# A change to a kernel

A Trainium2 kernel in raw Bass. Each change is traced through the code before it is run; then its result is given, and at the end why.

## The inputs

From the reference program:

~~~python
D_MODEL = 1024
BATCH = 1
SEQ = 2048
DEPTH = 1
EXPAND = 2
D_MIX = EXPAND * D_MODEL
D_CONV = D_MIX // 2
D_GMLP = D_MIX - D_CONV
CONV_GROUPS = 8
CONV_GROUP_DIM = D_CONV // CONV_GROUPS
GMLP_HEADS = 8
GMLP_HEAD_DIM = D_GMLP // GMLP_HEADS
CONV_WIDTH = 31
CONV_HALF = CONV_WIDTH // 2
CHUNK = 128
EPS = 1e-6
D_IN = 3 * D_CONV + 3 * D_GMLP
SPLITS = (D_CONV, 2 * D_CONV, 3 * D_CONV, 3 * D_CONV + D_GMLP, 3 * D_CONV + 2 * D_GMLP)
_first_inputs = first_inputs
_narrow_inputs = first_inputs
D_MIX_2 = D_MODEL
HYENA_WIDTH = D_MIX_2 // 2
POOL_WIDTH = D_MIX_2 - HYENA_WIDTH
HYENA_ORDER = 2
N_DIRECTIONS = 2
SHORT_CONV = 3
FILTER_EMB = 33
FILTER_BANDS = (FILTER_EMB - 1) // 2
FILTER_HIDDEN = 64
FAST_DECAY_PCT = 0.3
SLOW_DECAY_PCT = 1.5
DECAY_TARGET = 1e-2
POOL_WINDOWS = (2, 4, 8, 16)
POOL_GROUP = POOL_WIDTH // len(POOL_WINDOWS)
HYENA_IN = (HYENA_ORDER + 1) * HYENA_WIDTH
PROJ_WIDTH = HYENA_IN + HYENA_WIDTH + 2 * POOL_WIDTH
GRID_W = 64
ATT_HEADS = 8
def setup_inputs(seed=0):
    out = dict(first_inputs(seed))
    for name, value in second_inputs(seed + 1).items():
        if name != "x":
            out[name + "_2"] = value
    for name, value in third_inputs(seed + 2).items():
        if name != "x":
            out[name + "_3"] = value
    return out
def setup_inputs(seed=0):
    import zlib
    import numpy as np
    out = dict(_drawn_inputs(seed))
    spreads = {}
    factors = {'b_out_3': 8.0}
    for name, (base, spread) in spreads.items():
        noise = np.random.default_rng([zlib.crc32(name.encode()), seed]).standard_normal(out[name].shape)
        drawn = base * np.exp(spread * noise) if base else spread * noise
        out[name] = __import__('jax').numpy.asarray(drawn.astype(out[name].dtype))
    for name, factor in factors.items():
        out[name] = (out[name] * factor).astype(out[name].dtype)
    return out
~~~

## The kernel

This version passes the check below. Parts that the changes do not touch are left out, as marked.

~~~python
import math
from contextlib import ExitStack
import numpy as np
import concourse.bass as bass
from concourse import mybir
F32 = mybir.dt.float32
F32R = mybir.dt.float32r
ACT = mybir.ActivationFunctionType
ALU = mybir.AluOpType
AXX = mybir.AxisListType.X
S_LEN = 2048
D = 1024
# ... lines 13 to 20 left out
    def up(self, ev):
        self.n[0] += self.step
        if self.c.counting:
            assert ev not in self.at, ev
            self.at[ev] = self.n[0]
        assert self.at[ev] == self.n[0], ev
        return self.sem, self.step
# ... lines 28 to 34 left out
    def wait_ge(self, sem, value):
        return self
    def then_inc(self, sem, value):
        return self
# ... lines 39 to 45 left out
        self.c, self.banks = c, banks
        self.restart()
        self.bank, self.before = {}, {}
# ... lines 49 to 53 left out
        self.before[key] = self.held.get(b)
# ... lines 55 to 59 left out
def make_context(nc, ctx, A):
    c = K()
    c.nc, c.A, c.counting = nc, A, True
# ... lines 63 to 70 left out
    def dsig(name, on=None):
        return sig(name, on, 16)
    c.sig, c.dsig = sig, dsig
# ... lines 74 to 78 left out
    c.banks = Banks(c, c.P)
# ... lines 80 to 85 left out
    def view(name, off, *dims, r=False):
        n = 1
        for d in dims:
            n *= d
        assert off + n <= c.NF, (name, off, dims)
        v = nc.alloc_sbuf_tensor_at(name, [128, n], F32R if r else F32, offset=base + 4 * off, align_bytes=4)[:, :]
        if len(dims) == 2:
            return v.rearrange("p (a b) -> p a b", b=dims[1])
        if len(dims) == 3:
            return v.rearrange("p (a b c) -> p a b c", b=dims[1], c=dims[2])
        return v
    c.view = view
    c.ident = view("ident", take(128), 128)
    c.ones = view("ones", take(128), 128)
# ... lines 100 to 103 left out
    c.R0 = 1330
    c.R1 = c.R0 + 16384
    c.R2 = c.R0 + 32768
    c.HH = [view(f"hh{tb}", c.R0 + 8192 * tb, 8, 512, r=True) for tb in range(4)]
# ... lines 108 to 110 left out
    c.Y = nc.dram_tensor("y_tiles", (16, 128, S_LEN), F32, kind="Internal").ap()
    c.GD = nc.dram_tensor("g_tiles", (24, 128, S_LEN), F32, kind="Internal").ap()
    c.const_ld, c.const_ms = dsig("const_ld"), sig("const_ms")
    c.by_act, c.by_dve = sig("bank_read_by_act"), sig("bank_read_by_dve")
    c.w_raw = [dsig(f"w_raw{i}") for i in range(2)]
    c.w_hi, c.w_lo = sig("w_hi"), sig("w_lo")
    c.proj = sig("proj_done")
    c.ht_hi, c.ht_lo_dve, c.ht_lo_pool = sig("ht_hi"), sig("ht_lo_dve"), sig("ht_lo_pool")
    c.rows_tr = sig("rows_turned")
# ... lines 120 to 123 left out
    return c.by_act[key] if key in c.by_act.at else c.by_dve[key]
def take_bank(e, c, key, banks=None):
    banks = banks or c.banks
    p = banks.take(key)
    before = banks.before[key]
    if before is not None:
        e.wait_ge(*emptied(c, before))
    return p
def row(A, name):
    a = A[name]
    return a[0, :] if len(a.shape) == 2 else a
class Stream:
# ... lines 136 to 138 left out
        self.H = c.view(f"wsplit_{blk}", off + 2048, ring, 2048, r=True)
# ... lines 140 to 156 left out
    def high(self, e, n):
        c = self.c
        e.wait_ge(*c.w_raw[n % 2][self.blk, n])
        e.activation(self.H[:, n % self.ring, 0:1024], self.raw[:, n % 2, :], ACT.Copy).then_inc(*c.w_hi.up((self.blk, n)))
    def low(self, e, n):
        c = self.c
        e.wait_ge(*c.w_hi[self.blk, n])
        e.tensor_tensor(self.H[:, n % self.ring, 1024:2048], self.raw[:, n % 2, :], self.H[:, n % self.ring, 0:1024],
                        ALU.subtract).then_inc(*c.w_lo.up((self.blk, n)))
# ... lines 166 to 173 left out
    def rows(self, e, out, n, i):
        c, s = self.c, n % self.ring
        tb, j = i // 4, (i % 4) * 128
# ... lines 177 to 184 left out
def out_half(e, c, p, KT, yh, yl, WO, h, before=None):
# ... lines 186 to 193 left out
def rsqrt(e, c, out, in_, scale, chain, ev):
    e.activation(out, in_, ACT.Ln, scale=scale, bias=c.eps[:in_.shape[0], :]).then_inc(*chain.up((ev, 0)))
    e.wait_ge(*chain[ev, 0])
    return e.activation(out, out, ACT.Exp, scale=-0.5).then_inc(*chain.up((ev, 1)))
def transform_constants():
# ... lines 199 to 217 left out
    wa = np.zeros((128, 2, 128))
# ... lines 219 to 228 left out
    for b in range(32):
        for q in range(2):
            j = 2 * b + q
            re, im = slice(64 * q, 64 * q + 32), slice(64 * q + 32, 64 * q + 64)
            if j:
                th = TWO_PI * ((n2 * (j + 128 * k2)) % 4096) / 4096
                cs, sn = np.cos(th), np.sin(th)
# ... lines 236 to 246 left out
            for v in range(1, 32):
                f = 128 * v if v < 16 else 64 + 128 * (v - 16)
                row, cc = (re, 0) if v < 16 else (im, 1)
# ... lines 250 to 260 left out
    L = S_LEN
# ... lines 262 to 268 left out
    tb = np.stack([2048 - n - 32 * i for n in range(32)])
# ... lines 270 to 324 left out
def b1_layout(c):
    L = c.b1 = K()
    R0, R2, view, take = c.R0, c.R2, c.view, c.take
# ... lines 328 to 342 stand in the diff
    o = R2 + 10240
    L.AP = [view("conv_in0", o, 2080), view("conv_in1", o + 2080, 2080)]
    L.CV = view("conv_acc", o + 4160, 2048)
    L.sgt = view("b1_sig", o + 6208, 2, 512)
    L.ost = view("b1_ost", o + 7232, 2, 512)
    L.bst = view("v_stats", take(384), 16, 24)
    L.mv, L.rs = view("v_mv", take(32), 16, 2), view("v_rs", take(16), 16)
    L.s2 = view("x1_ss", take(32), 2, 16)
    L.WO = view("wo1", R0, 16, 2048, r=True)
    L.woraw = view("wo1_raw", R2 + 12288, 4, 1024)
    L.LD = view("o1_ld", R2, 4, 1024)
    L.BT, L.wsT = view("sg_bias", R2 + 4096, 8, 128), view("w_s_t", R2 + 5120, 8, 128)
    L.fg, L.gate = view("final_g", R2 + 6144, 1024), view("gate_b", R2 + 7168, 1024)
    p = [R2 + 8192, R2 + 12288]
    L.yh = [view(f"o1_yh{q}", p[q], 2, 1024, r=True) for q in range(2)]
    L.yl = [view(f"o1_yl{q}", p[q] + 2048, 2, 1024, r=True) for q in range(2)]
    L.sq = [view(f"o1_sq{q}", p[q] + 1024, 1024) for q in range(2)]
    L.red = [view(f"o1_red{q}", p[q] + 3072, 256) for q in range(2)]
    L.mu = [view(f"o1_mu{q}", p[q] + 3328, 128) for q in range(2)]
    L.rsd = [view(f"o1_rsd{q}", p[q] + 3456, 128) for q in range(2)]
    L.X, L.CB = view("o1_x", R2 + 16384, 1024), [L.LD[:, 0, :], view("o1_conv", R2 + 17408, 1024)]
    L.T = [view(f"o1_t{q}", p[q], 1024) for q in range(2)]
    L.sq0 = view("o1_sq_first", p[0] + 2048, 1024)
    L.GR = c.nc.dram_tensor("gate_row", (1024,), F32, kind="Internal").ap()
    L.VR = c.nc.dram_tensor("v_rows", (S_LEN, D), F32, kind="Internal").ap()
    L.slots, n = [], 0
    for ch in range(8):
        L.slots += [("w", n), ("w", n + 1)]
        for tb in range(4):
# ... lines 372 to 376 left out
        for tb in range(4):
# ... lines 378 to 383 left out
    L.conv, jobs = {}, []
    for at, s in enumerate(L.slots):
        many = {"glu": 4, "a": 4, "gate": 4, "bg": 2, "u": 2, "v": 6, "conv": 62}.get(s[0], 0)
        L.conv[at], jobs = jobs[:many], jobs[many:]
        if s[0] == "conv":
            jobs = [(s[1], h, j) for h in range(2) for j in range(31)]
    L.conv_rest = jobs
    L.ostr, L.sgr, L.sg_user = {}, {}, {}
# ... lines 392 to 399 left out
    L.ost_at = {n: s for s, n in L.ostr.items()}
    sig, dsig = c.sig, c.dsig
    L.par_zero, L.par_ld, L.par_tr = sig("par_zero"), dsig("par_ld"), sig("par_turned")
    L.x_ld = [dsig(f"x_ld{q}") for q in range(4)]
    L.ost_out = [dsig(f"b1_out{q}", L.x_ld[q]) for q in range(2)]
    L.wa_ld = [dsig(f"w_ada_ld{q}") for q in range(2)]
    L.brow_ld = dsig("gate_bias_ld")
    L.stat, L.scaled = sig("b1_row_stats"), sig("b1_rows_scaled")
    L.ada, L.ms_done = sig("ada_done"), sig("ada_shift_scale")
    L.gate_st = dsig("gate_row_st")
# ... lines 410 to 415 stand in the diff
    c.wo_ld, c.wo_hi, c.wo_lo_dve, c.wo_lo_pool = L.wo_ld, L.wo_hi, L.wo_lo_dve, L.wo_lo_pool
    L.mv_done, L.o_ld, L.c_ld = sig("v_mean_var"), [dsig(f"o1_ld{q}") for q in range(4)], dsig("o1_const_ld")
    L.o_act, L.o_dve, L.o_pool, L.o_pe = sig("o1_act"), sig("o1_dve"), sig("o1_pool"), sig("o1_pe")
    L.cv_ld = [L.o_ld[0], dsig("o1_conv_ld", L.brow_ld)]
    L.xin, L.x1_st = dsig("o1_x_ld"), dsig("x1_st")
def b1_sp(e, c):
    L, A = c.b1, c.A
# ... lines 423 to 437 stand in the diff
                e.wait_ge(*L.conv_step[ch, h, 30])
                e.dma_start(c.Y[ch][:, h * 1024:(h + 1) * 1024], L.CV[:, h * 1024:(h + 1) * 1024]) \
                    .then_inc(*L.cv_out[h].up(ch))
    for at, s in enumerate(L.slots):
# ... lines 442 to 447 stand in the diff
                e.wait_ge(*L.conv_step[7, 1, 30])
                e.wait_ge(*L.cv_out[0][7])
                e.wait_ge(*L.cv_out[1][7])
            for k in range(i - 2, i + 2):
                b1_wo_load(e, c, k)
# ... lines 453 to 458 stand in the diff
                b1_conv_load(e, c, 0)
                b1_gate_load(e, c, 0)
                b1_v_load(e, c, 0)
                b1_u_load(e, c, 0)
# ... lines 463 to 468 stand in the diff
        e.wait_ge(*(L.wo_lo_pool if k % 2 else L.wo_lo_dve)[1, k - 4])
    e.dma_start(L.woraw[:, k % 4, :], c.A["w_out"][0][k * 128:(k + 1) * 128, :]).then_inc(*L.wo_ld[k % 4].up((1, k)))
def by_channels(dram, i):
    return dram[:, :, i * 128:(i + 1) * 128].rearrange("k p t -> p k t")
def b1_conv_load(e, c, i):
    L = c.b1
    e.dma_start(L.CB[i % 2].rearrange("p (k t) -> p k t", k=8), by_channels(c.Y[0:8], i)).then_inc(*L.cv_ld[i % 2].up(("conv", i)))
def b1_gate_load(e, c, i):
    L = c.b1
    e.dma_start(L.LD[:, 1, :].rearrange("p (k t) -> p k t", k=8), by_channels(c.GD[0:8], i)).then_inc(*L.o_ld[1].up(i))
def b1_v_load(e, c, i):
    L = c.b1
    e.dma_start(L.LD[:, 2, :], L.VR[i * 128:(i + 1) * 128, :]).then_inc(*L.o_ld[2].up(i))
def b1_u_load(e, c, i):
    L = c.b1
    e.dma_start(L.LD[:, 3, :].rearrange("p (k t) -> p k t", k=8), by_channels(c.Y[8:16], i)).then_inc(*L.o_ld[3].up(i))
def b1_out_sp(e, c):
    L = c.b1
# ... lines 487 to 505 left out
def b1_projected(c):
    L = c.b1
    return [c.proj[1, 46, ("v", 14)], c.w_lo[1, 47], c.by_act["v", 46, 3, 14], L.bn[3, 14, 1], L.cv_out[0][7], L.cv_out[1][7],
            L.ost_out[0].end(), L.ost_out[1].end(), L.wo_lo_dve[1, 10], L.wo_lo_pool[1, 11]]
def b1_act(e, c):
    L, A, col = c.b1, c.A, c.col
    e.wait_ge(*c.const_ms["eps"])
    e.wait_ge(*L.par_zero[0])
    for tile, table in enumerate((PROWS1, PROWS2)):
        at = 0
        for name, n in table:
            e.dma_start(L.praw[at:at + n, tile, :], flat_rows(A[name])).then_inc(*L.par_ld.up(name))
            at += n
# ... lines 519 to 553 stand in the diff
                if n == 3:
                    e.wait_ge(*c.by_dve["par"])
                L.W.free(e, n, lambda m: (m, 3) if m < 40 else (m - m % 2, ("v", 14)))
                L.W.high(e, n)
        elif s[0] in ("glu", "bg"):
            kind, n, ch, tb = s
            r = L.sgr[s]
            e.wait_ge(*c.proj[1, n, tb])
# ... lines 562 to 568 stand in the diff
            if s[0] == "gate":
                kind, n, ch, tb = s
# ... lines 571 to 574 left out
                e.dma_start(c.GD[ch][:, tb * 512:(tb + 1) * 512], L.ost[:, r % 2, :]).then_inc(*L.ost_out[r % 2].up((1, r)))
            else:
# ... lines 577 to 579 left out
                e.activation(L.ost[:, r % 2, :], c.banks[s][:, :], ACT.Copy).then_inc(*c.by_act.up(s))
# ... lines 581 to 589 left out
        elif s[0] == "u":
# ... lines 591 to 593 left out
            e.dma_start(c.Y[8 + ch][:, tb * 512:(tb + 1) * 512], L.ost[:, r % 2, :]).then_inc(*L.ost_out[r % 2].up((1, r)))
    b1_out_act(e, c)
def b1_ost_free(e, c, r):
    L = c.b1
    if r >= 2:
        e.wait_ge(*L.ost_out[r % 2][1, r - 2])
        before = L.ost_at[r - 2]
# ... lines 601 to 603 left out
    L = c.b1
    e.wait_ge(*L.wo_ld[k % 4][1, k])
    e.activation(L.WO[:, k, 0:1024], L.woraw[:, k % 4, :], ACT.Copy).then_inc(*L.wo_hi.up((1, k)))
def b1_first_act(e, c, i):
    L, A = c.b1, c.A
# ... lines 609 to 625 left out
    L, q = c.b1, i % 2
# ... lines 627 to 636 left out
    L, q = c.b1, i % 2
# ... lines 638 to 647 left out
def b1_out_act(e, c):
    L, A = c.b1, c.A
    for s in b1_projected(c):
        e.wait_ge(*s)
    def high(i):
        q = i % 2
        e.wait_ge(*L.o_pool["u", i])
        e.activation(L.yh[q][:, 1, :], L.LD[:, 3, :], ACT.Copy).then_inc(*L.o_act.up(("h1", i)))
        e.wait_ge(*L.o_dve["w", i])
        if i >= 2:
            e.wait_ge(*L.o_act["x1sq", i - 2])
        e.activation(L.yh[q][:, 0, :], L.CB[q], ACT.Copy).then_inc(*L.o_act.up(("h0", i)))
    def result(i):
        s, T = L.s2[:, 0, i:i + 1], L.T[i % 2]
        e.wait_ge(*L.o_pool["x", i])
        e.activation(T, L.X, ACT.Square, accum_out=s).then_inc(*L.o_act.up(("xsq", i)))
# ... lines 664 to 667 left out
        e.activation(T, L.X, ACT.Square, accum_out=L.s2[:, 1, i:i + 1]).then_inc(*L.o_act.up(("x1sq", i)))
# ... lines 669 to 672 left out
    e.wait_ge(*L.gate_st[0])
    e.dma_start(L.gate, L.GR.partition_broadcast(128)).then_inc(*L.c_ld.up("gate"))
    e.wait_ge(*L.mv_done[15])
    rsqrt(e, c, L.rs[:, 1:16], L.mv[:, 1:16, 1:2].rearrange("p a b -> p (a b)"), 1.0, L.o_act, "rs")
    for i in range(16):
# ... lines 678 to 681 left out
        if i < 15:
            b1_norm_act(e, c, i + 1)
            high(i + 1)
    result(15)
    e.wait_ge(*L.o_act["x1sq", 15])
    rsqrt(e, c, c.rstd2, L.s2[:, 1, :], 1.0 / D, L.o_act, "rstd2")
def b1_dve(e, c):
    L, col = c.b1, c.col
    e.memset(c.ones, 1.0).then_inc(*c.const_ms.up("ones"))
    e.memset(c.eps, EPS).then_inc(*c.const_ms.up("eps"))
    e.memset(c.zb[:, :], 0.0).then_inc(*c.const_ms.up("zb"))
# ... lines 693 to 724 stand in the diff
    e.wait_ge(*L.pads[3])
    def conv(steps):
        for ch, h, j in steps:
            a, v = L.AP[ch % 2], L.CV[:, h * 1024:(h + 1) * 1024]
            if j == 0:
                e.wait_ge(*c.by_dve["a", 5 * ch + 1, ch, 3])
                if ch:
                    e.wait_ge(*L.cv_out[h][ch - 1])
                e.tensor_scalar(v, a[:, h * 1024:(h + 1) * 1024], c.convw(0, ch), cb[:, ch:ch + 1], ALU.mult, ALU.add) \
                    .then_inc(*L.conv_step.up((ch, h, 0)))
            else:
                e.wait_ge(*L.conv_step[ch, h, j - 1])
                e.scalar_tensor_tensor(v, a[:, h * 1024 + j:(h + 1) * 1024 + j], c.convw(j, ch), v, ALU.mult, ALU.add) \
                    .then_inc(*L.conv_step.up((ch, h, j)))
    for at, s in enumerate(L.slots):
        if s[0] == "a":
# ... lines 741 to 744 left out
            if ch >= 2:
                e.wait_ge(*L.conv_step[ch - 2, 1, 30])
# ... lines 747 to 753 left out
            b1_ost_free(e, c, q)
            e.tensor_tensor(L.ost[:, q % 2, :], c.banks[s][:, :], L.sgt[:, r % 2, :], ALU.mult).then_inc(*c.by_dve.up(s))
# ... lines 756 to 761 stand in the diff
            if g == 3 and i % 4 == 0 and i:
                for k in (i - 4, i - 2):
# ... lines 764 to 769 left out
def b1_wo_low(e, c, k, done):
    L = c.b1
    e.wait_ge(*L.wo_hi[1, k])
    e.tensor_tensor(L.WO[:, k, 1024:2048], L.woraw[:, k % 4, :], L.WO[:, k, 0:1024], ALU.subtract).then_inc(*done.up((1, k)))
def b1_first_dve(e, c, i):
    L = c.b1
# ... lines 776 to 794 left out
    L, q = c.b1, i % 2
# ... lines 796 to 813 left out
    L, q = c.b1, i % 2
# ... lines 815 to 839 left out
def b1_out_dve(e, c):
    L = c.b1
    for s in b1_projected(c):
        e.wait_ge(*s)
    def low(i):
        q = i % 2
        e.wait_ge(*L.o_act["h0", i])
        e.tensor_tensor(L.yl[q][:, 0, :], L.CB[q], L.yh[q][:, 0, :], ALU.subtract).then_inc(*L.o_dve.up(("l0", i)))
    def gated(i):
        e.wait_ge(*L.o_pe["out", i, 1])
        if i == 0:
            e.wait_ge(*L.c_ld["gate"])
# ... lines 852 to 862 left out
    for i in range(16):
# ... lines 864 to 869 left out
        if i < 15:
            b1_norm_dve(e, c, i + 1)
            low(i + 1)
    gated(15)
# ... lines 874 to 892 stand in the diff
        if s[0] == "v" and s[2] == 3 and s[3] == 10:
# ... lines 894 to 896 left out
    def low(i):
        q, ug = i % 2, L.LD[:, 3, :]
        e.wait_ge(*L.o_act["h1", i])
        e.tensor_tensor(L.yl[q][:, 1, :], ug, L.yh[q][:, 1, :], ALU.subtract).then_inc(*L.o_pool.up(("l1", i)))
    low(0)
# ... lines 902 to 910 left out
def b1_units(e, c, i):
    L = c.b1
# ... lines 913 to 916 left out
def b1_pe(e, c):
    L = c.b1
    e.wait_ge(*c.const_ld["pair"])
    e.wait_ge(*c.const_ms["zb"])
    p = take_bank(e, c, "par")
    e.wait_ge(*L.par_ld["cw1"])
    for t in range(4):
# ... lines 924 to 954 stand in the diff
            p = take_bank(e, c, s)
            e.wait_ge(*c.w_lo[1, n])
# ... lines 957 to 959 left out
            L.W.cols(e, p, n, tb).then_inc(*c.proj.up((1, n, tb)))
        elif s[0] == "v":
            kind, n, g, i = s
            p = take_bank(e, c, s)
# ... lines 964 to 969 stand in the diff
        e.wait_ge(*s)
    for i in range(16):
# ... lines 972 to 981 left out
        for h in range(2):
            p = take_bank(e, c, ("out", 1, i, h))
            t = out_half(e, c, p, 16, lambda k: L.yh[q][:, k // 8, (k % 8) * 128:(k % 8) * 128 + 128],
                         lambda k: L.yl[q][:, k // 8, (k % 8) * 128:(k % 8) * 128 + 128], L.WO, h, before if h == 0 else None)
# ... lines 986 to 991 stand in the diff
        e.wait_ge(*L.c_ld["ws"])
        wsr = L.X.rearrange("p (a b) -> p a b", b=128)
        for g in range(2):
            p = take_bank(e, c, ("wsT", g))
# ... lines 996 to 998 left out
    elif i == 6:
        for g in range(2):
            p = take_bank(e, c, ("sum", g))
            e.wait_ge(*c.by_act["wsT", g])
            e.matmul(p[:, :], c.ones, L.wsT[:, 4 * g:4 * g + 4, :], start=True, stop=True).then_inc(*L.o_pe.up(("sum", g)))
    elif i == 8:
        b1_means(e, c, 0)
def b1_means(e, c, i):
    L = c.b1
    p = take_bank(e, c, ("st", i))
    e.wait_ge(*L.o_dve["red", i, 1])
    e.matmul(p[:, 0:256], c.ones, L.red[i % 2], start=True, stop=True).then_inc(*L.o_pe.up(("st", i)))
# ... lines 1011 to 1017 left out
def ht_load(e, c, blk, X, tok, rows, tiles):
    for i in tiles:
        if i >= 8:
            e.wait_ge(*c.rows_tr[blk, 8 * (i // 4 - 2) + 7])
        e.wait_ge(*tok(i))
        e.dma_start(rows[:, i % 8, :], X[i * 128:(i + 1) * 128, :]).then_inc(*c.row_ld[i % 8].up((blk, i)))
def ht_pe(e, c, blk, rows, ready):
    for tb in range(4):
# ... lines 1026 to 1032 left out
def b2_layout(c):
    L = c.b2 = K()
    R0, R2, view, sig, dsig = c.R0, c.R2, c.view, c.sig, c.dsig
# ... lines 1036 to 1038 left out
    L.W = Stream(c, 2, R2, 3, [(w_in, q * 128) for q in cols], lambda n: 1)
    o = R2 + 8192
    L.rows = view("b2_rows", o, 8, 1024)
    L.B = [view(f"b2_b{i}", o + 2064 * i, 2064) for i in range(4)]
    L.ost = view("b2_ost", o + 8256, 4, 512)
    L.ec = view("edge_counts", o + 10304, 4, 16)
    at_pw = c.take(512)
    L.pw = view("pool_w", at_pw, 4, 128)
    L.WF, L.Z, L.H = view("mlp_w", o + 8256, 3, 128), view("mlp_z", o + 8640, 512), view("mlp_h", o + 9152, 512)
    L.V, L.Q, L.fc = view("mlp_v", o + 9664, 512), view("mlp_q", at_pw, 512), view("mlp_fc", o + 10304, 8)
    L.GG = c.nc.dram_tensor("filter_hidden", (128, S_LEN), F32, kind="Internal").ap()
    L.slots = []
# ... lines 1051 to 1076 left out
    L.ostr = {}
# ... lines 1078 to 1080 left out
    B = c.b1
    L.pw_ld, L.ec_ld = dsig("pool_w_ld", B.wa_ld[0]), dsig("edge_ld", B.wa_ld[1])
    L.scaled = sig("b2_rows_scaled", B.scaled)
    L.pads, L.pool_step, L.taps = sig("b2_pads", B.pads), sig("pool_step"), sig("taps")
    L.mixed, L.turned = sig("pool_mixed", B.par_tr), sig("time_turned")
    L.st_out = dsig("time_out", B.cv_out[0])
    L.zero, L.m_ld, L.z_ld0, L.g_st = sig("mlp_zero"), dsig("mlp_ld"), dsig("mlp_z_ld", B.wa_ld[0]), dsig("hidden_st", B.par_ld)
    L.mlp_pe, L.mlp_dve, L.mlp_act = sig("mlp_pe"), sig("mlp_dve"), sig("mlp_act")
    L.TT, L.ST = L.B[2][:, 0:2048], L.B[3][:, 0:2048]
    o = R0 + 49929
    at_w = [R0, R0 + 2048, R0 + 4096, R0 + 30720, R0 + 32768, R0 + 34816, R0 + 10240, R0 + 12288]
    L.WO, L.woraw = [view(f"wo2_{k}", a, 2048, r=True) for k, a in enumerate(at_w)], [view(f"wo2_raw{k}", a, 2048) for k, a in enumerate(at_w)]
    L.ZT, L.YP = [view("y2_z0", R0 + 14336, 2, 2048), view("y2_z1", R0 + 22528, 2, 2048)], [view("y2_p0", R0 + 36864, 2, 2048), view("y2_p1", R0 + 6144, 2, 2048)]
    L.UT = [view("y2_u0", R0 + 18432, 2, 2048), view("y2_u1", R0 + 43008, 2, 2048)]
    L.yh, L.yl = [view(f"o2_yh{q}", R0 + 26624 + 2048 * q, 1024, r=True) for q in range(2)], [view(f"o2_yl{q}", R0 + 27648 + 2048 * q, 1024, r=True) for q in range(2)]
    L.yg, L.T, L.junk = view("o2_gated", R0 + 40960, 512), view("o2_t", R0 + 41472, 1024), view("o2_junk", R0 + 42496, 512)
    L.sq, L.pg = view("o2_sq", R0 + 47104, 1024), view("post_g", R0 + 48128, 1024)
    L.X = view("o2_x", R0 + 49152, 2, 1024)
    L.sm = view("o2_sum", c.base, 2, 128)
    L.st = view("o2_st", c.take(16), 2, 8)
    L.hb, L.tb, L.sb = Banks(c, [(c.P[0], c.P[1]), (c.P[2], c.P[3]), (c.P[4], c.P[5])]), Banks(c, [c.P[6]]), Banks(c, [c.P[7]])
    L.o_act, L.o_dve, L.o_pool, L.o_pe = sig("o2_act"), sig("o2_dve"), sig("o2_pool"), sig("o2_pe")
def o2_signals(c):
    L, B, H = c.b2, c.b1, c.hy
# ... lines 1105 to 1117 left out
def mlp_loads(c):
    L, A = c.b2, c.A
# ... lines 1120 to 1127 left out
def b2_sp(e, c):
    L, A = c.b2, c.A
# ... lines 1130 to 1377 left out
JOBS = [(0, 0), (0, 1), (1, 0), (1, 1), (0, 2), (0, 3), (1, 2), (1, 3)]
def hy_layout(c):
# ... lines 1380 to 1395 left out
    L.SH = [c.nc.dram_tensor(f"sh{i}", (32, 128, 128), F32, kind="Internal").ap() for i in range(3)]
    L.gen_ld, L.ld, L.wx_ld, L.wi_ld = dsig("hy_gen_ld", c.b2.m_ld), dsig("hy_const_ld", c.b1.par_ld), dsig("hy_big_ld"), dsig("hy_wi_ld", c.b1.c_ld)
    L.dr_ld, L.dec_ld, L.dr_add = dsig("hy_d_ld"), [dsig(f"hy_dec_ld{r}") for r in range(2)] + [dsig("hy_dec_ld2", c.b1.cv_out[1]), dsig("hy_dec_ld3", c.b1.wa_ld[1])], sig("hy_d_added")
    B = c.b1
# ... lines 1400 to 1422 left out
def hy_sp(e, c):
    L, A = c.hy, c.A
# ... lines 1425 to 1432 left out
    def dec_load(i, groups):
        cs = slice(JOBS[i][1] * 128, (JOBS[i][1] + 1) * 128)
# ... lines 1435 to 1446 left out
    def d_load(i):
        if i:
            e.wait_ge(*L.pe["binv", i - 1, 7])
# ... lines 1450 to 1461 left out
    for i in range(8):
# ... lines 1463 to 1465 left out
        e.dma_start(L.GT[:, :], c.GD[8 + 4 * (od + 1) + ch]).then_inc(*L.g_ld.up(i))
        if i < 6:
            dec_load(i + 2, range(4))
        if 1 <= i < 7 and JOBS[i + 1][0] == 0:
            u_load(i + 1)
# ... lines 1471 to 1477 stand in the diff
        rows = L.SH[2].rearrange("b q n -> (b q) n").rearrange("(p m) n -> p m n", m=32)
        for g in range(4):
            e.dma_start(L.T2[:, 8 * g:8 * g + 8, :], rows[:, 8 * g:8 * g + 8, :]).then_inc(*L.b_ld[g].up(i))
# ... lines 1481 to 1486 stand in the diff
        e.dma_start(dst, src).then_inc(*L.ld.up(n))
# ... lines 1488 to 1505 left out
    def phase(name, i):
        od, ch = JOBS[i]
        cs = slice(ch * 128, (ch + 1) * 128)
        if name == "kgen":
            ak_free(i, "kgen")
            for g in range(8):
                e.wait_ge(*L.pe["wk", i, g])
                e.activation(flat(L.AK[:, 4 * g:4 * g + 4, :]), c.banks["wk", i, g][:, :], ACT.Copy).then_inc(*c.by_act.up(("wk", i, g)))
            rows = L.SH[0].rearrange("b q n -> (b q) n").rearrange("(p m) n -> p m n", m=32)
# ... lines 1515 to 1522 left out
        elif name == "da":
# ... lines 1524 to 1530 left out
            rows = L.SH[1].rearrange("b q n -> (b q) n").rearrange("(p m) n -> p m n", m=32)
# ... lines 1532 to 1539 left out
        elif name == "kspec":
            for g in range(1, 8, 2):
# ... lines 1542 to 1545 left out
                for h in range(2):
                    hs = slice(64 * h, 64 * h + 64)
# ... lines 1548 to 1565 left out
def hy_dve(e, c):
    L = c.hy
    def phase(name, i):
# ... lines 1569 to 1590 left out
        elif name == "kspec":
            for g in range(0, 8, 2):
# ... lines 1593 to 1596 left out
                for h in range(2):
                    hs = slice(64 * h, 64 * h + 64)
# ... lines 1599 to 1635 left out
def hy_pe(e, c):
# ... lines 1637 to 1639 left out
    def phase(name, i):
        od, ch = JOBS[i]
        cs = slice(ch * 128, (ch + 1) * 128)
# ... lines 1643 to 1673 left out
        elif name == "db":
            for g in range(8):
# ... lines 1676 to 1682 left out
                t.then_inc(*L.pe.up(("db", i, g)))
        elif name == "binv":
            for g in range(8):
# ... lines 1686 to 1692 left out
                t.then_inc(*L.pe.up(("binv", i, g)))
        elif name == "ainv":
            for g in range(4):
                e.wait_ge(*L.b_ld[g][i])
            for jg in range(4):
                p = take_bank(e, c, ("ai", i, jg))
                for e_ in range(2):
                    n2 = 16 * e_ + 4 * jg
# ... lines 1701 to 1730 stand in the diff
        e.wait_ge(*c.wo_hi[2, k])
        e.scalar_tensor_tensor(L.WO[k][:, 1024:2048], L.woraw[k][:, 1024:2048], o2_gain(c, k), L.WO[k][:, 0:1024], ALU.mult, ALU.subtract) \
            .then_inc(*c.wo_lo_dve.up((2, k)))
def o2_gain(c, k):
    return c.col(("norm_h_g_2", "norm_p_g_2")[k // 4])[:, k % 4:k % 4 + 1]
def tile_rows(X, i):
# ... lines 1737 to 1745 stand in the diff
        if i >= 2:
            e.wait_ge(*L.x2_st[i % 2][i - 2])
        e.dma_start(L.X[:, i % 2, :], tile_rows(c.X1, i)).then_inc(*L.x_ld[i % 2].up(i))
    for i in range(2):
        x_ld(i)
    for i in range(16):
        e.wait_ge(*L.o_pool[i])
        e.dma_start(tile_rows(c.X2, i), L.X[:, i % 2, :]).then_inc(*L.x2_st[i % 2].up(i))
        if i + 2 < 16:
            x_ld(i + 2)
def o2_act(e, c):
    L = c.b2
    for k in range(8):
        e.wait_ge(*L.wo_ld[k][k])
        e.activation(L.WO[k][:, 0:1024], L.woraw[k][:, 1024:2048], ACT.Copy, scale=o2_gain(c, k)).then_inc(*c.wo_hi.up((2, k)))
    def prep(i):
        b = i % 2
        if i < 1:
            for r in range(2):
                e.wait_ge(*L.yp_ld[r][1])
# ... lines 1766 to 1770 left out
        for r in range(2):
            y = L.YP[r].rearrange("p k (n j) -> p j k n", j=16)[:, i, :, :]
            hs = slice(512 + 256 * r, 768 + 256 * r)
            e.activation(L.yh[b][:, hs].rearrange("p (k n) -> p k n", k=2), y, ACT.Copy).then_inc(*L.o_act.up(("hi", i, 1 + r)))
            e.activation(L.sq[:, hs].rearrange("p (k n) -> p k n", k=2), y, ACT.Square).then_inc(*L.o_act.up(("sq", i, 1 + r)))
        e.wait_ge(*c.by_dve["turn2", i])
        e.activation(L.yh[b][:, 0:512], L.yg, ACT.Copy).then_inc(*L.o_act.up(("hi", i, 0)))
# ... lines 1778 to 1806 left out
def o2_dve(e, c):
    L = c.b2
    def gate(i):
# ... lines 1810 to 1813 left out
        for r in range(2):
            e.wait_ge(*L.z_ld[r][1])
            z = L.ZT[r].rearrange("p q (n j) -> p j q n", j=16)[:, i, :, :]
            hs = slice(256 * r, 256 * r + 256)
# ... lines 1818 to 1821 left out
    def low(i):
        b = i % 2
        for r in range(2):
            y = L.YP[r].rearrange("p k (n j) -> p j k n", j=16)[:, i, :, :]
            hs = slice(512 + 256 * r, 768 + 256 * r)
            e.wait_ge(*L.o_act["hi", i, 1 + r])
            e.tensor_tensor(L.yl[b][:, hs].rearrange("p (k n) -> p k n", k=2), y, L.yh[b][:, hs].rearrange("p (k n) -> p k n", k=2), ALU.subtract) \
                .then_inc(*L.o_dve.up(("lo", i, 1 + r)))
        e.wait_ge(*L.o_act["hi", i, 0])
        e.wait_ge(*c.by_dve["turn2", i])
        e.tensor_tensor(L.yl[b][:, 0:512], L.yg, L.yh[b][:, 0:512], ALU.subtract).then_inc(*L.o_dve.up(("lo", i, 0)))
        e.wait_ge(*L.o_act["sq", i, 0])
        if i:
            e.wait_ge(*L.o_pe["sum", i - 1])
        e.tensor_reduce(L.sm[:, :, :], L.sq.rearrange("p (g k n) -> p g n k", g=2, k=4), AXX, ALU.add).then_inc(*L.o_dve.up(("sum", i)))
    def both(i, h):
        st, hs = L.st[:, i % 2, :], slice(512 * h, 512 * h + 512)
# ... lines 1839 to 1882 left out
def o2_pe(e, c):
    L = c.b2
    def turn(i):
        p = take_bank(e, c, ("turn2", i), L.tb)
        for q in range(4):
            t = e.transpose(p[:, q * 128:(q + 1) * 128], L.UT[q // 2][:, q % 2, i * 128:(i + 1) * 128], c.ident)
        t.then_inc(*L.o_pe.up(("turn", i)))
# ... lines 1890 to 1924 left out
def b3_layout(c):
    L = c.b3 = K()
    view, sig, dsig, R0 = c.view, c.sig, c.dsig, c.R0
# ... lines 1928 to 1967 left out
    def dram(name, *shape):
        return c.nc.dram_tensor(name, shape, F32, kind="Internal").ap()
# ... lines 1970 to 1977 left out
    H, B1, B2 = c.hy, c.b1, c.b2
# ... lines 1979 to 2186 left out
def levels(L, n):
    tb, hd, d, h_ = L.units[n]
    s, out = n % 2, []
    for B, X in ((128, L.X[0]), (64, L.X[1]), (32, L.X[2])):
        h = B // 2
        qs, ks = (slice(h, B), slice(0, h)) if d == 0 else (slice(0, h), slice(h, B))
# ... lines 2193 to 2209 left out
def b3_sp(e, c):
    L, A = c.b3, c.A
# ... lines 2212 to 2262 left out
    def visit_values(v, g):
        pr, groups, g0, g1 = L.visits[v]
        s, cs = v % 2, slice(pr * 128, (pr + 1) * 128)
# ... lines 2266 to 2418 left out
def b3_act(e, c):
# ... lines 2420 to 2446 left out
    def element(n):
        tb, hd, d, h = L.units[n]
        s, qs = n % 2, n % 4
# ... lines 2450 to 2557 left out
def b3_dve(e, c):
# ... lines 2559 to 2625 left out
    def element(n):
        tb, hd, d, h = L.units[n]
        s, qs = n % 2, n % 4
# ... lines 2629 to 3117 left out
def kernel(**inputs):
# ... lines 3119 to 3126 left out
    for name, a in arrays.items():
        A[name[3:]] = nc.dram_tensor(name, a.shape, mybir.dt.from_np(a.dtype), kind="ExternalInput").ap()
# ... lines 3129 to 3132 left out
~~~

## The check

Each version is built for the chip and then run in the instruction-level simulator with its race detector on. The run must end, and the outputs must be finite and agree with the reference within bounds. A version can fail by a data race, a semaphore race, a deadlock, NaN or inf, wrong values, a read of memory that it has not written, or a refusal by the build. The simulator fills memory that was never written with NaN and refuses most reads of bytes that still belong to an earlier tile.

## Change 1, to the kernel above

~~~diff
--- before.py
+++ after.py
@@ -328,15 +328,16 @@
     param_cols(c)
     L.ss, L.rstd = view("b1_ss", take(16), 16), view("b1_rstd", take(16), 16)
     L.ms, L.cs = view("b1_ms", take(16), 16), view("b1_cs", take(8), 8)
-    L.rows = [view(f"b1_x{i}", R0 + 3 * 8192 + i * 1024, 1024) for i in range(8)] + \
-             [view(f"b1_x{8 + i}", R2 + 10240 + i * 1024, 1024) for i in range(8)]
-    L.wa = view("w_ada", R0, 6, 8, 512)
+    L.rows = [view(f"b1_x{i}", R0 + 16384 + i * 1024, 1024) for i in range(16)]
+    L.wa = view("w_ada", R0, 4, 8, 512)
+    L.xt = [view(f"x_t{tb}", o, 8, 512) for tb, o in enumerate((R2 + 10240, R2 + 14336, R0 + 16384, R0 + 24576))]
+    L.wg = [view(f"w_gate{q}", R2 + 1024 * q, 8, 128) for q in range(2)]
     w_in = c.A["w_in"][0]
     tiles = [(w_in, col * 128) for ch in range(8) for col in (8 + ch, ch, 16 + ch, 40 + ch, 24 + ch)] + \
             [(w_in, 4096 + g * 128) for g in range(8)]
     L.W = Stream(c, 1, R2, 4, tiles, lambda n: 2 if n > 40 and n % 2 else 1)
     L.srow = view("ada_row", R2 + 2048, 2048)
-    L.grow, L.brow = view("gate_row_sb", R2 + 4096, 1024), view("gate_bias", R2 + 5120, 1024)
+    L.grow, L.brow = view("gate_row_sb", R2 + 10240, 1024), view("gate_bias", R2 + 11264, 1024)
     L.tmp = view("ht_tmp", R2 + 6144, 4, 512)
     L.junk = view("b1_junk", R2 + 6144, 1024)
     L.praw = view("par_raw", R2 + 8192, 4, 128)
@@ -410,6 +411,8 @@
     L.pads = sig("conv_pads")
     L.conv_step = sig("conv_step")
     L.cv_out = [dsig(f"conv_out{h}") for h in range(2)]
+    L.x_in = [dsig(f"x_in{q}", s) for q, s in enumerate(L.cv_out + L.x_ld[2:4])]
+    L.ws_ld = [dsig(f"w_scale_ld{q}", s) for q, s in enumerate(L.wa_ld + [L.brow_ld, L.gate_st])]
     L.bn = sig("v_stats_done")
     L.wo_ld = [dsig(f"wo_ld{r}") for r in range(4)]
     L.wo_hi, L.wo_lo_dve, L.wo_lo_pool = sig("wo_hi"), sig("wo_lo_dve"), sig("wo_lo_pool")
@@ -423,15 +426,12 @@
     e.dma_start(c.ident, A["k_ident"]).then_inc(*c.const_ld.up("ident"))
     e.dma_start(c.pair[:, :, :], A["k_pair"]).then_inc(*c.const_ld.up("pair"))
     w_ada = A["w_ada"][0]
-    for n in range(6):
-        e.dma_start(L.wa[:, n, :, :], w_ada[:, n * 512:(n + 1) * 512].rearrange("(k p) n -> p k n", p=128)) \
-            .then_inc(*L.wa_ld[n // 4].up(n))
+    for i in range(8):
+        e.dma_start(L.rows[i], A["x"][0][i * 128:(i + 1) * 128, :]).then_inc(*L.x_in[i // 4].up(i))
+    for n in range(4):
+        e.dma_start(L.wa[:, n, :, :], w_ada[:, n * 512:(n + 1) * 512].rearrange("(k p) n -> p k n", p=128)).then_inc(*L.ws_ld[n].up(n))
     L.W.load(e, 0)
     L.W.load(e, 1)
-    e.wait_ge(*L.ada[("row", 3)])
-    e.dma_start(L.brow[0:1, :], A["b_ada"][0:1, 2048:3072]).then_inc(*L.brow_ld.up(0))
-    e.wait_ge(*c.by_dve["gate", 1])
-    e.dma_start(L.GR.rearrange("(o n) -> o n", o=1), L.grow[0:1, :]).then_inc(*L.gate_st.up(0))
     def conv_out(steps):
         for ch, h, j in steps:
             if j == 30:
@@ -442,6 +442,11 @@
         if s[0] == "w":
             for n in L.W.todo[s[1]]:
                 L.W.load(e, n + 2)
+        if s[0] == "v" and s[2] == 2:
+            b1_gate_part(e, c, s[3] // 2)
+        if s[0] == "v" and s[2] == 3 and s[3] == 2:
+            e.wait_ge(*c.by_dve["gate", 7])
+            e.dma_start(L.GR.rearrange("(o n) -> o n", o=1), L.grow[0:1, :]).then_inc(*L.gate_st.up(0))
         if s[0] == "v" and s[2] == 3 and s[3] % 4 == 2:
             i = s[3]
             if i == 2:
@@ -453,6 +458,7 @@
             if i == 2:
                 e.wait_ge(*c.proj[1, 44, ("v", 14)])
                 e.wait_ge(*c.w_lo[1, 47])
+                e.wait_ge(*L.ada["gate", 7])
                 r = L.ostr["v", 46, 3, 0]
                 for q in (r - 1, r):
                     e.wait_ge(*L.ost_out[q % 2][1, q])
@@ -463,6 +469,15 @@
         conv_out(L.conv[at])
     conv_out(L.conv_rest)
     b1_out_sp(e, c)
+def b1_gate_part(e, c, q):
+    L = c.b1
+    if q == 0:
+        e.wait_ge(*L.conv_step[7, 1, 30])
+        e.dma_start(L.brow[0:1, :], c.A["b_ada"][0:1, 2048:3072]).then_inc(*L.brow_ld.up(0))
+        e.wait_ge(*c.w_lo[1, 47])
+    if q >= 2:
+        e.wait_ge(*L.ada["gate", q - 2])
+    e.dma_start(L.wg[q % 2], c.A["w_ada"][0][:, 2048 + 128 * q:2176 + 128 * q].rearrange("(k p) n -> p k n", p=128)).then_inc(*L.wa_ld[q % 2].up(q))
 def b1_wo_load(e, c, k):
     L = c.b1
     if k >= 4:
@@ -519,35 +534,47 @@
     cw = A["conv_w"].rearrange("l w o (t p) -> (l w o t) p", p=128)
     e.dma_start(L.praw[0:124, 2, :], cw[0:124, :]).then_inc(*L.par_ld.up("cw0"))
     e.dma_start(L.praw[0:124, 3, :], cw[124:248, :]).then_inc(*L.par_ld.up("cw1"))
-    for i in range(16):
-        e.dma_start(L.rows[i], A["x"][0][i * 128:(i + 1) * 128, :]).then_inc(*L.x_ld[i // 4].up(i))
+    for i in range(8, 16):
+        e.dma_start(L.rows[i], A["x"][0][i * 128:(i + 1) * 128, :]).then_inc(*L.x_in[i // 4].up(i))
+    def squares(h):
+        for i in range(8 * h, 8 * h + 8):
+            e.wait_ge(*L.x_in[i // 4][i - i % 4 + 3])
+            if i:
+                e.wait_ge(*L.stat["sq", i - 1])
+            e.activation(L.junk, L.rows[i], ACT.Square, accum_out=L.ss[:, i:i + 1]).then_inc(*L.stat.up(("sq", i)))
+        e.wait_ge(*L.stat["sq", 8 * h + 7])
+        hs = slice(8 * h, 8 * h + 8)
+        rsqrt(e, c, L.rstd[:, hs], L.ss[:, hs], 1.0 / D, L.stat, ("rstd", h))
+    def ada_row(n):
+        e.wait_ge(*L.ada["mm", n])
+        e.activation(L.srow[0:1, n * 512:(n + 1) * 512], c.banks["ada", n][0:1, :], ACT.Copy).then_inc(*c.by_act.up(("ada", n)))
+    def turned(tb):
+        for n in range(8 * tb, 8 * tb + 8, 2):
+            e.wait_ge(*c.rows_tr[1, n])
+            e.activation(L.xt[tb][:, n % 8, :], c.banks["ht", 1, n][:, :], ACT.Copy).then_inc(*c.by_act.up(("ht", 1, n)))
     e.wait_ge(*c.by_dve["par"])
     e.activation(L.cs, col("c"), ACT.Silu).then_inc(*L.stat.up("cs"))
-    for i in range(16):
-        e.wait_ge(*L.x_ld[i // 4][i - i % 4 + 3])
-        if i:
-            e.wait_ge(*L.stat["sq", i - 1])
-        e.activation(L.junk, L.rows[i], ACT.Square, accum_out=L.ss[:, i:i + 1]).then_inc(*L.stat.up(("sq", i)))
-    e.wait_ge(*L.stat["sq", 15])
-    rsqrt(e, c, L.rstd, L.ss, 1.0 / D, L.stat, "rstd")
-    for n in range(4):
-        e.wait_ge(*L.ada["mm", n])
-        e.activation(L.srow[0:1, n * 512:(n + 1) * 512], c.banks["ada", n][0:1, :], ACT.Copy).then_inc(*c.by_act.up(("ada", n)))
-    for tb in range(4):
-        if tb == 2:
-            e.wait_ge(*L.ada["gate", 1])
-        for k in range(8):
-            n = 8 * tb + k
-            e.wait_ge(*c.by_dve["ht", 1, n])
-            e.activation(c.HH[tb][:, k, :], L.tmp[:, n % 4, :], ACT.Copy).then_inc(*c.ht_hi.up((1, n)))
+    squares(0)
+    ada_row(0)
+    turned(0)
+    ada_row(1)
+    squares(1)
+    turned(1)
+    ada_row(2)
+    ada_row(3)
+    turned(2)
+    turned(3)
+    e.wait_ge(*L.ada["rows"])
+    for n in range(2):
+        L.W.high(e, n)
+    for n in range(32):
+        e.wait_ge(*L.ms_done["h", n])
+        e.activation(c.HH[n // 8][:, n % 8, :], L.tmp[:, n % 4, :], ACT.Copy).then_inc(*c.ht_hi.up((1, n)))
     for s in L.slots:
         if s[0] == "w":
             for n in L.W.todo[s[1]]:
-                if n == 0:
-                    e.wait_ge(*L.ada["row", 3])
-                if n == 1:
-                    e.wait_ge(*L.gate_st[0])
-                    e.wait_ge(*c.by_dve["gate", 1])
+                if n < 2:
+                    continue
                 if n == 2:
                     e.wait_ge(*c.ht_lo_dve[1, 30])
                     e.wait_ge(*c.ht_lo_pool[1, 31])
@@ -562,7 +589,7 @@
             if r >= 2:
                 e.wait_ge(*c.by_dve[L.sg_user[r - 2]])
             if r == 0:
-                e.wait_ge(*c.rows_tr[1, 31])
+                e.wait_ge(*L.ms_done["h", 15])
             e.activation(L.sgt[:, r % 2, :], c.banks[s][:, :], ACT.Sigmoid if kind == "glu" else ACT.Silu).then_inc(*c.by_act.up(s))
         elif s[0] in ("gate", "v"):
             r = L.ostr[s]
@@ -693,32 +720,40 @@
     e.memset(L.praw[:, :, :], 0.0).then_inc(*L.par_zero.up(0))
     e.wait_ge(*L.par_tr[3])
     e.tensor_copy(c.pcol[:, :, :].rearrange("p a b -> p (a b)"), c.banks["par"][:, :]).then_inc(*c.by_dve.up("par"))
-    e.wait_ge(*L.stat["rstd", 1])
-    for i in range(16):
-        e.tensor_scalar(L.rows[i], L.rows[i], L.rstd[:, i:i + 1], None, ALU.mult).then_inc(*L.scaled.up(i))
+    def scaled(h):
+        e.wait_ge(*L.stat[("rstd", h), 1])
+        for i in range(8 * h, 8 * h + 8):
+            e.tensor_scalar(L.rows[i], L.rows[i], L.rstd[:, i:i + 1], None, ALU.mult).then_inc(*L.scaled.up(i))
+    def turned(tb):
+        for n in range(8 * tb + 1, 8 * tb + 8, 2):
+            e.wait_ge(*c.rows_tr[1, n])
+            e.tensor_copy(L.xt[tb][:, n % 8, :], c.banks["ht", 1, n][:, :]).then_inc(*c.by_dve.up(("ht", 1, n)))
+    scaled(0)
+    turned(0)
+    scaled(1)
+    turned(1)
+    turned(2)
     ba = col("b_ada")
-    e.wait_ge(*L.ada["row", 3])
+    e.wait_ge(*L.ada["rows"])
     e.wait_ge(*c.by_dve["par"])
     e.tensor_tensor(L.ms, c.banks["adac"][:, 0:16], ba[:, 0:16], ALU.add).then_inc(*c.by_dve.up("adac"))
     e.wait_ge(*c.by_dve["adac"])
     e.scalar_tensor_tensor(L.ms[:, 8:16], L.ms[:, 8:16], 1.0, col("norm_g"), ALU.add, ALU.mult).then_inc(*L.ms_done.up(0))
     e.wait_ge(*L.ms_done[0])
     for tb in range(4):
-        if tb == 2:
-            e.wait_ge(*L.brow_ld[0])
-            for n in range(2):
-                e.wait_ge(*L.ada["gate", n])
-                e.tensor_tensor(L.grow[0:1, n * 512:(n + 1) * 512], c.banks["gate", n][0:1, :],
-                                L.brow[0:1, n * 512:(n + 1) * 512], ALU.add).then_inc(*c.by_dve.up(("gate", n)))
+        if tb == 0:
+            turned(3)
         for k in range(8):
             n = 8 * tb + k
-            e.wait_ge(*c.rows_tr[1, n])
+            e.wait_ge(*(c.by_dve if n % 2 else c.by_act)["ht", 1, n])
             if n >= 4:
                 e.wait_ge(*(c.ht_lo_pool if n % 2 else c.ht_lo_dve)[1, n - 4])
-            e.tensor_scalar(L.tmp[:, n % 4, :], c.banks["ht", 1, n][:, :], L.ms[:, 8 + k:9 + k], L.ms[:, k:k + 1],
-                            ALU.mult, ALU.add).then_inc(*c.by_dve.up(("ht", 1, n)))
+            e.tensor_scalar(L.tmp[:, n % 4, :], L.xt[tb][:, k, :], L.ms[:, 8 + k:9 + k], L.ms[:, k:k + 1],
+                            ALU.mult, ALU.add).then_inc(*L.ms_done.up(("h", n)))
             if k % 2 == 0:
                 e.wait_ge(*c.ht_hi[1, n])
+                if n == 24:
+                    e.wait_ge(*c.rows_tr[1, 31])
                 e.tensor_tensor(c.HL[tb][:, k, :], L.tmp[:, n % 4, :], c.HH[tb][:, k, :], ALU.subtract) \
                     .then_inc(*c.ht_lo_dve.up((1, n)))
     cb = col("conv_b")
@@ -756,6 +791,12 @@
         elif s[0] == "v":
             kind, n, g, i = s
             r = L.ostr[s]
+            if (g == 2 and i) or (g == 3 and i == 0):
+                q = (i // 2 if g == 2 else 8) - 1
+                qs = slice(128 * q, 128 * q + 128)
+                e.wait_ge(*L.brow_ld[0])
+                e.wait_ge(*L.ada["gate", q])
+                e.tensor_tensor(L.grow[0:1, qs], c.banks["gate", q][0:1, 0:128], L.brow[0:1, qs], ALU.add).then_inc(*c.by_dve.up(("gate", q)))
             e.wait_ge(*c.by_act[s])
             for h in range(2):
                 e.bn_stats(L.bst[:, i + h, 6 * g:6 * g + 6], L.ost[:, r % 2, h * 256:(h + 1) * 256]).then_inc(*L.bn.up((g, i, h)))
@@ -874,19 +915,24 @@
     result(15)
 def b1_pool(e, c):
     L = c.b1
+    for n in range(2):
+        L.W.low(e, n)
     for tb in range(4):
         for k in range(1, 8, 2):
             n = 8 * tb + k
             e.wait_ge(*c.ht_hi[1, n])
+            if tb == 3:
+                e.wait_ge(*c.rows_tr[1, 31])
             e.tensor_tensor(c.HL[tb][:, k, :], L.tmp[:, n % 4, :], c.HH[tb][:, k, :], ALU.subtract).then_inc(*c.ht_lo_pool.up((1, n)))
-    e.wait_ge(*c.rows_tr[1, 31])
+    e.wait_ge(*L.ms_done["h", 15])
     for q, (a, b) in enumerate(((0, 15), (2063, 2080))):
         for h in range(2):
             e.memset(L.AP[h][:, a:b], 0.0).then_inc(*L.pads.up(2 * q + h))
     for s in L.slots:
         if s[0] == "w":
             for n in L.W.todo[s[1]]:
-                L.W.low(e, n)
+                if n >= 2:
+                    L.W.low(e, n)
         if s[0] == "v" and s[2] == 3 and s[3] % 4 == 0 and s[3]:
             for k in (s[3] - 3, s[3] - 1):
                 b1_wo_low(e, c, k, L.wo_lo_pool)
@@ -924,31 +970,31 @@
         e.transpose(p[:, t * 128:(t + 1) * 128], L.praw[:, t, :], c.ident).then_inc(*L.par_tr.up(t))
     pc = take_bank(e, c, "adac")
     e.wait_ge(*L.stat["cs"])
-    e.wait_ge(*L.wa_ld[0][3])
-    for n in range(4):
+    def ada(n):
         p = take_bank(e, c, ("ada", n))
+        e.wait_ge(*L.ws_ld[n][n])
         for k in range(8):
             t = e.matmul(p[0:1, :], L.cs[:, k:k + 1], L.wa[:, n, k, :], start=k == 0, stop=k == 7)
         t.then_inc(*L.ada.up(("mm", n)))
-        e.wait_ge(*c.by_act["ada", n])
-        for q in range(4):
-            t = e.matmul(pc[:, 4 * n + q:4 * n + q + 1], L.srow[0:1, (4 * n + q) * 128:(4 * n + q + 1) * 128], c.ones[0:1, 0:1],
-                         start=True, stop=True)
-        t.then_inc(*L.ada.up(("row", n)))
-    for tb in range(4):
-        if tb == 2:
-            e.wait_ge(*L.wa_ld[1][5])
-            for n in range(2):
-                p = take_bank(e, c, ("gate", n))
-                for k in range(8):
-                    t = e.matmul(p[0:1, :], L.cs[:, k:k + 1], L.wa[:, 4 + n, k, :], start=k == 0, stop=k == 7)
-                t.then_inc(*L.ada.up(("gate", n)))
+    def turn(tb):
         e.wait_ge(*L.scaled[4 * tb + 3])
         for k in range(8):
             p = take_bank(e, c, ("ht", 1, 8 * tb + k))
             for j in range(4):
                 t = e.transpose(p[:, j * 128:(j + 1) * 128], L.rows[4 * tb + j][:, k * 128:(k + 1) * 128], c.ident)
             t.then_inc(*c.rows_tr.up((1, 8 * tb + k)))
+    ada(0)
+    turn(0)
+    ada(1)
+    turn(1)
+    ada(2)
+    ada(3)
+    turn(2)
+    e.wait_ge(*c.by_act["ada", 3])
+    for n in range(16):
+        t = e.matmul(pc[:, n:n + 1], L.srow[0:1, n * 128:(n + 1) * 128], c.ones[0:1, 0:1], start=True, stop=True)
+    t.then_inc(*L.ada.up("rows"))
+    turn(3)
     for s in L.slots:
         if s[0] in ("glu", "a", "gate", "bg", "u"):
             kind, n, ch, tb = s
@@ -964,6 +1010,8 @@
             e.wait_ge(*c.w_lo[1, n + 1])
             L.W.rows(e, p[:, 0:256], n, i)
             L.W.rows(e, p[:, 256:512], n, i + 1).then_inc(*c.proj.up((1, n, ("v", i))))
+            if (g == 2 and i) or (g == 3 and i == 0):
+                b1_gate_row(e, c, (i // 2 if g == 2 else 8) - 1)
             if g == 3:
                 b1_first_pe(e, c, i)
     for s in b1_projected(c):
@@ -986,6 +1034,13 @@
             t.then_inc(*L.o_pe.up(("out", i, h)))
             if h == 0 and i == 0:
                 b1_means(e, c, 1)
+def b1_gate_row(e, c, q):
+    L = c.b1
+    p = take_bank(e, c, ("gate", q))
+    e.wait_ge(*L.wa_ld[q % 2][q])
+    for k in range(8):
+        t = e.matmul(p[0:1, 0:128], L.cs[:, k:k + 1], L.wg[q % 2][:, k, :], start=k == 0, stop=k == 7)
+    t.then_inc(*L.ada.up(("gate", q)))
 def b1_first_pe(e, c, i):
     L = c.b1
     if i == 4:
@@ -1471,7 +1526,7 @@
         if i < 7:
             d_load(i + 1)
         else:
-            o2_early_loads(e, c)
+            o2_more_loads(e, c)
         if i:
             e.wait_ge(*L.pe["ainv", i - 1, 3])
         e.wait_ge(*L.b_st[i, 3])
@@ -1481,6 +1536,8 @@
         if i < 6:
             dec_load(i + 2, range(4, 8))
             k_load(i + 2)
+        if i == 6:
+            o2_early_loads(e, c)
 def hy_act(e, c):
     L, A = c.hy, c.A
     for n, (dst, src) in enumerate([(L.WK, A["k_wk"]), (flat(L.WA), A["k_wa"]), (flat(L.WAI), A["k_wai"]), (L.sg, A["k_sg"])]):
@@ -1701,30 +1758,28 @@
                     t = e.matmul(p[:, :], L.WAI[:, e_, :], flat(L.T2[:, n2:n2 + 4, :]), start=e_ == 0, stop=e_ == 1)
                 t.then_inc(*L.pe.up(("ainv", i, jg)))
     hy_phases(phase)
+def o2_weights(e, c, k):
+    L = c.b2
+    e.dma_start(L.woraw[k][:, 1024:2048], c.A["w_out_2"][0][k * 128:(k + 1) * 128, :]).then_inc(*L.wo_ld[k].up(k))
 def o2_early_loads(e, c):
-    L, H, A = c.b2, c.hy, c.A
-    def weights(k):
-        e.dma_start(L.woraw[k][:, 1024:2048], A["w_out_2"][0][k * 128:(k + 1) * 128, :]).then_inc(*L.wo_ld[k].up(k))
+    L, H = c.b2, c.hy
     e.wait_ge(*H.pe["ks", 7, 7])
     for k in range(3):
-        weights(k)
-    e.wait_ge(*H.pe["db", 7, 7])
-    for k in range(3, 6):
-        weights(k)
+        o2_weights(e, c, k)
     e.wait_ge(*H.a_st[7, 3])
     for q in range(2):
         e.wait_ge(*H.y_st[q].end())
         e.dma_start(L.UT[0][:, q, :], c.GD[4 + q]).then_inc(*L.u_ld.up(q))
+def o2_more_loads(e, c):
+    L, H = c.b2, c.hy
+    e.wait_ge(*H.pe["db", 7, 7])
+    for k in range(3, 6):
+        o2_weights(e, c, k)
     e.wait_ge(*H.prod[7, 7])
     for k in range(6, 8):
-        weights(k)
+        o2_weights(e, c, k)
     for q in range(2):
         e.dma_start(L.ZT[0][:, q, :], c.GD[q]).then_inc(*L.z_ld[0].up(q))
-    e.wait_ge(*H.pe["binv", 7, 7])
-    for q in range(2):
-        e.dma_start(L.ZT[1][:, q, :], c.GD[2 + q]).then_inc(*L.z_ld[1].up(q))
-    for q in range(2):
-        e.dma_start(L.YP[0][:, q, :], c.Y[4 + q]).then_inc(*L.yp_ld[0].up(q))
 def o2_weights_low(e, c):
     L = c.b2
     for k in range(8):
@@ -1737,9 +1792,13 @@
     return X.rearrange("(n j) d -> j n d", j=16)[i]
 def o2_sp(e, c):
     L, H, A = c.b2, c.hy, c.A
+    e.wait_ge(*H.pe["binv", 7, 7])
     e.wait_ge(*H.b_st[7, 3])
+    for r in range(2):
+        for q in range(2):
+            e.dma_start(L.YP[r][:, q, :], c.Y[4 + 2 * r + q]).then_inc(*L.yp_ld[r].up(q))
     for q in range(2):
-        e.dma_start(L.YP[1][:, q, :], c.Y[6 + q]).then_inc(*L.yp_ld[1].up(q))
+        e.dma_start(L.ZT[1][:, q, :], c.GD[2 + q]).then_inc(*L.z_ld[1].up(q))
     e.wait_ge(*c.by_dve["ai", 7, 3])
     e.dma_start(L.pg, A["post_norm_g_2"][0, :].partition_broadcast(128)).then_inc(*L.pg_ld.up(0))
     def x_ld(i):
~~~

### Trace

1. The hunks, in order.
 - Layout: `L.rows` becomes 16 tiles of 1024 at R0+16384. `L.wa` shrinks to 4 blocks at R0. New `L.xt` (four [8,512]) and `L.wg` (two [8,128] at R2). `L.grow`/`L.brow` move to R2+10240 and R2+11264.
 - Signals: `x_in` on cv_out and x_ld[2:4]; `ws_ld` on wa_ld, brow_ld, gate_st.
 - b1_sp: x rows 0..7 and w_ada blocks 0..3 load first; gate weights load in v slots of g 2; the gate row store moves to g 3, i 2, with a wait on `L.ada["gate", 7]`.
 - b1_act: squares in halves, ada rows, even `turned` copies; tiles 0 and 1 split before the HH copies.
 - b1_dve: odd `turned` copies, tmp from `xt`, gate adds in v slots.
 - b1_pool: low(0), low(1) first; waits for HL[3] and the pads.
 - b1_pe: `ada(n)` interleaved with `turn(tb)`, the sixteen `pc` matmuls late, `b1_gate_row`.
 - o2: loads split between `o2_early_loads`, `o2_more_loads` and `o2_sp`.

2. Layout overlaps. wa covers R0..R0+16384 and rows R0+16384..R0+32768, so they are disjoint. xt[2] = R0+16384..20480 covers rows 0..3 and HH[2]; xt[3] = R0+24576..28672 covers rows 8..11 and HH[3]. Is a row overwritten before it is turned? xt[2] is written after `rows_tr[1, 16]` and up, behind turn(0) on PE. xt[3] is written after rows_tr 24 and up, behind turn(2). HH[2][k] lands on xt[2][k] only after `L.ms_done["h", n]`, whose instruction is the reader of that slice. These close.

3. HL[3] would be R0+28672..32768, going by the 8192 spacing of HH (the HL line is left out). That is rows 12..15, read by turn(3). `if n == 24: e.wait_ge(*c.rows_tr[1, 31])` on DVE and `if tb == 3:` on Pool close it. HH[0] and HH[1] cover wa; ACT first passes `e.wait_ge(*L.ada["rows"])`, which follows all four ada groups on PE. The same wait guards srow against `L.W.high(e, 0)`.

4. R2 overlaps. xt[0] and xt[1] cover R2+10240..18432, later conv_in, conv_acc, sgt and ost. Pads and the first sgt write wait for `L.ms_done["h", 15]`, the last reader of xt[1]. tmp[0..1] shares bytes with junk; DVE passes `L.stat[("rstd", 1), 1]` in `scaled(1)` before any tmp write. Closed.

5. Shared semaphores. x_in[0] counts four loads to 64 and is always waited at its fourth; cv_out[0] starts at 80, issued by the same SP. ws_ld[2] reaches 16, waited by PE in ada(2), long before the brow load makes 32. wa_ld[0] goes 16, then 32 for q=0; q=2 waits `L.ada["gate", 0]`, whose matmul waited for 32. No foreign increment can meet a wait here.

6. Banks. PE takes, in program order: par, adac, ada 0, ht 0..7, ada 1, ht 8..15, ada 2, ada 3, ht 16..23, ht 24..31. `c.banks = Banks(c, c.P)`, and `c.P[7]` is the highest index used elsewhere. `take_bank` waits `emptied(c, before)`, with `self.before[key] = self.held.get(b)`, so a bank still held costs a wait on its last holder's reader. The lines that pick b are left out; five lines stand between `self.bank, self.before = {}, {}` and this one, which leaves little room for more than a restart and a turning counter. The rest of this step takes a turning counter over eight banks.

   Numbered from par at bank 0: adac 1, ada 0 at 2, ht 0..4 at 3..7, ht 5 at 0, ht 6 at 1. Thus ht 6 is the eighth take after adac and meets its bank. Is adac emptied by then?

7. The reader of adac is `e.tensor_tensor(L.ms, c.banks["adac"][:, 0:16], ...).then_inc(*c.by_dve.up("adac"))`. On DVE it stands after `turned(0)`, `scaled(1)`, `turned(1)`, `turned(2)` and `e.wait_ge(*L.ada["rows"])`. On PE, "rows" is incremented after turn(0), ada(1), turn(1), ada(2), ada(3) and turn(2).

   So PE in turn(0), at k=6, waits for by_dve["adac"]. DVE in `turned(0)` passes rows_tr 1, 3 and 5 and then waits for rows_tr 7, which PE has not issued. Even without that, DVE would wait for "rows", which lies behind the stalled PE instruction.

   Could another engine empty the bank? "adac" is counted only in by_dve, at that one line. ACT is in `turned(0)` too, waiting for rows_tr 6. Nothing outside the cycle breaks it.

8. What did the removed order do? PE took par, adac, ada 0..3 and finished every `pc` matmul before the first ht bank; ht 3 then met bank 1 with DVE already able to read adac after `L.ada["row", 3]`. The new order holds pc across eight takes and more. The cycle is independent of data and timing. Reads ahead into SBUF queues do not help, because the PE queue stops at the wait itself.

9. Gate row, remaining part. `wg[q]` covers the raw slots; q=0 waits `c.w_lo[1, 47]`, the last reader of raw[1], after 46 on the same Pool queue. Whether tile 47 is split before the g 2 slots depends on the `todo` lines, which are left out. In `b1_gate_row` the moving operand is [128,128] into `p[0:1, 0:128]`, one bank, legal.

10. grow at R2+10240 is also sq0 and yl[0] (p[0]+2048). SP issues the store of grow at g 3, i 2, then conv_load(0). The printed wait on `L.gate_st[0]` stands in b1_out_act, just before GR is read back. The first writer of sq0 sits in left-out lines, so whether it is ordered behind the store's read is not shown. The Trainium skill's DMA page says completion is not FIFO per issuing engine, so issue order alone would not settle it. This is a possible race, much later in the run.

11. o2 loads. ZT[1], YP[0] and YP[1] move to o2_sp behind `H.pe["binv", 7, 7]` and `b_st[7, 3]`; yp_ld and z_ld keep two events each. `o2_early_loads` runs at i == 6 in hy_sp and waits `H.pe["ks", 7, 7]` before job 7's `b_ld`; ks precedes binv in the chain, but the intermediate SP loads for job 7 are partly left out. Nothing printed shows a fault.

12. Weighing. The pc bank held across turn(0) gives a cycle PE → DVE → PE on every schedule, provided banks are handed out in turn, as the visible lines suggest. It comes near the start, ahead of the possible grow/sq0 race of step 10. The forecast is a deadlock at the take of ht 6, with the data race as the second candidate should the bank picker avoid held banks.

Verdict before the run: it deadlocks (chance of passing: 13 in 100).

### Result

The version deadlocked.

~~~text
DeadlockException: Deadlock detected!
simulate(): machine quiescent with 47 timeline(s) still parked — deadlock:
  core 0 I-25149: parked on SemWait { wait: SyncWait { sync_type: semaphore, id: 107, ant_name: Some("w_lo"), wait_mode: sem_ge_imm, wait_value: Some(1), wait_reg: None }, receive_overhead_ns: 0 }
  core 0 I-28044: parked on SemWait { wait: SyncWait { sync_type: semaphore, id: 112, ant_name: Some("rows_turned"), wait_mode: sem_ge_imm, wait_value: Some(7), wait_reg: None }, receive_overhead_ns: 8 }
  core 0 I-320: parked on SemWait { wait: SyncWait { sync_type: semaphore, id: 103, ant_name: Some("bank_read_by_dve"), wait_mode: sem_ge_imm, wait_value: Some(14), wait_reg: None }, receive_overhead_ns: 29 }
[cut]
~~~

## Trying a fix

Steps 6 and 7 found it: the bank wait for 14 is par, twelve odd copies, adac; `rows_turned` 7 is ACT's ht 6. The message is cut. `adac` must be taken after turn(2). Step 10's store needs `gate_st` before conv_load(0), likely ahead of sq0's writer.

~~~diff
--- before.py
+++ after.py
@@ -460,4 +460,5 @@
                 e.wait_ge(*c.w_lo[1, 47])
                 e.wait_ge(*L.ada["gate", 7])
+                e.wait_ge(*L.gate_st[0])
                 r = L.ostr["v", 46, 3, 0]
                 for q in (r - 1, r):
@@ -969,5 +970,4 @@
     for t in range(4):
         e.transpose(p[:, t * 128:(t + 1) * 128], L.praw[:, t, :], c.ident).then_inc(*L.par_tr.up(t))
-    pc = take_bank(e, c, "adac")
     e.wait_ge(*L.stat["cs"])
     def ada(n):
@@ -991,4 +991,5 @@
     ada(3)
     turn(2)
+    pc = take_bank(e, c, "adac")
     e.wait_ge(*c.by_act["ada", 3])
     for n in range(16):
~~~

With eight turning banks, adac now follows ht 16 and meets ht 31, before which DVE reads it without needing turn(3). Every ht 0 to 30 meets par, an ada row or an ht tile that ACT or DVE empties in time. The added SP wait follows its own store and closes no cycle. Left-out split slots and the earlier o2 loads may still hide a race or a wait cycle; a pass is somewhat likelier than not. Chance of passing: 64 in 100.

The patched version passed the check.

The run confirms that moving the `adac` take cures the cycle; the patched version was not run on a chip. The added `gate_st` wait guesses at left-out lines. No run tested it alone, and nothing printed shows a need; it makes SP's next loads wait for the store. The forecast's "Every ht 0 to 30 meets par" is false: ht 0 to 5 take banks 2 to 7, not used before.

## Why change 1 failed

The code's `take_bank` decides the case: a take stops the PE queue until the bank's last holder has been read, so that read must need nothing that PE issues later. Before the change, PE finished every `pc` matmul before ht 0, and DVE could read adac ahead of the first transpose. A chip would hang too (not run): the waits are semaphore waits on separate instruction streams, and the Trainium skill's page on debugging hangs lists unsatisfiable waits as a cause.

The trace in hindsight. Steps 6 and 7 decided it, and the run bears out the turning counter over eight banks that step 6 took from left-out lines.

Two statements are wrong. Step 1 ties the wait on `L.ada["gate", 7]` to the gate row store; the store itself waits for `c.by_dve["gate", 7]`, and the other wait stands later in that slot. Step 11: "ZT[1], YP[0] and YP[1] move to o2_sp". `YP[1]` was already loaded there, so only `ZT[1]` and `YP[0]` moved.

Step 10's grow/sq0 doubt rests on left-out lines. The patched version waits for the store before `b1_conv_load(e, c, 0)`, so its pass does not tell whether the race was there. Step 9's doubt about the `todo` order and step 11's about left-out loads came to nothing in the check: the patched version keeps those lines and passed.

To carry over. When takes from a rotating bank pool, or the reads that empty its banks, are reordered, count the takes until each bank comes round and check that its read needs nothing that the same queue issues from that take on.
